# A change to a kernel

A Trainium2 kernel in Tile. Each change is traced through the code before it is run; then its result is given, and at the end why.

## The inputs

From the reference program:

~~~python
D_MODEL = 2048
BATCH = 1
SEQ = 512
DEPTH = 1
N_MIXERS = 4
D_FF = 4 * D_MODEL
NORM_EPS = 1e-6
FNET_GROUPS = 8
FNET_GC = D_MODEL // FNET_GROUPS
CONV_WIDTH = 31
GRID_W = 64
NA_HEADS = 16
NA_HEAD_DIM = D_MODEL // NA_HEADS
NA_WIN_H = 8
NA_WIN_W = 16
NA_QCOLS = 16
NA_KBAND = 2 * NA_WIN_W
S5_GC = 16
S5_GROUPS = D_MODEL // S5_GC
S5_STATE = 64
kernel_name = "hybrid_fnet_conformer_natten_s5_encoder"
~~~

The reference program's inputs, by name, type and shape:

~~~text
x: float32 [1, 512, 2048]
mix_norm: float32 [1, 2048]
fnet_w: float32 [1, 2048, 2048]
fnet_b: float32 [1, 2048]
conv_w_in: float32 [0, 2048, 4096]
conv_b_in: float32 [0, 4096]
conv_w_dw: float32 [0, 31, 2048]
conv_b_dw: float32 [0, 2048]
conv_ln_g: float32 [0, 2048]
conv_ln_b: float32 [0, 2048]
conv_w_out: float32 [0, 2048, 2048]
conv_b_out: float32 [0, 2048]
na_w_qkv: float32 [0, 2048, 6144]
na_q_gain: float32 [0, 128]
na_k_gain: float32 [0, 128]
na_rpb: float32 [0, 16, 15, 31]
na_w_o: float32 [0, 2048, 2048]
s5_w_in: float32 [0, 2048, 2048]
s5_a_re: float32 [0, 2, 128, 64]
s5_a_im: float32 [0, 2, 128, 64]
s5_log_dt: float32 [0, 2, 128]
s5_b_re: float32 [0, 2, 128, 64, 16]
s5_b_im: float32 [0, 2, 128, 64, 16]
s5_c_re: float32 [0, 2, 128, 16, 64]
s5_c_im: float32 [0, 2, 128, 16, 64]
s5_d: float32 [0, 128, 16]
s5_w_glu: float32 [0, 2048, 4096]
mlp_norm: float32 [1, 2048]
mlp_w1: float32 [1, 2048, 8192]
mlp_w2: float32 [1, 8192, 2048]
~~~

## The kernel

This version passes the check below.

~~~python
from contextlib import ExitStack
import numpy as np
import concourse.bass as bass
import concourse.tile as tile
from concourse import mybir
from concourse._compat import with_exitstack
F32 = mybir.dt.float32
F32R = mybir.dt.float32r
AF = mybir.ActivationFunctionType
ALU = mybir.AluOpType
P = 128
S = 512
D = 2048
DFF = 8192
G = 8
GC = D // G
EPS = 1e-6
NP = 258
NQ = 256
NT = P + 2 + P
NF = D // P
NE = 8
ZR = 40
AHEAD = 2
WARM = 10
WL0_AFTER = 11
FOLDS = (4, 5, 6, 7)
LOWS = (9, 9)
START = "zxc"
ADDED = (0, 1, 2)
SUM_AT = 5
HIGH0 = (6, 7)
SPLIT_WX = 11
X_COLS = 3
X_SPLIT = 5
HIGH1 = 2
LOW1 = (3, 3)
RAW_V = (0, 2, 4)
ORDERED = (mybir.EngineType.PE, mybir.EngineType.Activation, mybir.EngineType.DVE, mybir.EngineType.Pool)
NU = 64
BLK = 7 * 256
T1, T3, T2, T4, B11, B21, B22, B12 = range(8)
PRODUCTS = (("P1", 0, 0, B11), ("P2", 0, 1, B21), ("P4", 0, 2, T4), ("P6", 1, 2, T2), ("P7", 1, 0, T3), ("P5", 1, 1, T1), ("P3", 1, 3, B22))
ORTHO = 1.0 / float(np.sqrt(S * GC))
_A = np.arange(128)
_B = np.r_[128, 255:128:-1]
_GROUPS = np.arange(G)[:, None] * GC
_COLS = (_GROUPS[:, :, None] + np.stack([_A, _B])[None]).ravel()
_HALF = np.arange(128)
_FIRST = np.r_[_HALF, 128, 256 - _HALF[1:]]
_ORDER = np.r_[_FIRST, S - _FIRST[1:], 256]
_C1 = [("cc", P + 1), ("ss", P - 1)]
_C2 = [("tab", 4 * NT), ("zq", 1), ("sx", 1)]
_C3 = [("ex", G * P)]
def _offsets(parts):
    off, at = {}, 0
    for name, n in parts:
        off[name] = at
        at += n
    return off, at
def _constants():
    c = np.arange(P)
    odd = (c % 2).astype(np.float64)
    cc = np.cos(2 * np.pi * ((c[:, None] * c[None, :]) % GC) / GC)
    cc[0] = 1 - odd
    cc[:, 0] = 1 - odd
    ss = np.sin(2 * np.pi * ((c[:, None] * c[None, :]) % GC) / GC)
    c1 = [cc, odd[:, None], ss[:, 1:]]
    kp = np.r_[_HALF, 128, 0]
    kq = np.r_[128, _HALF[1:]]
    tabs = []
    for t in range(4):
        n = _ORDER.reshape(2, P, 2)[t // 2, :, t % 2, None]
        tabs += [np.cos(2 * np.pi * ((n * kp) % S) / S) * ORTHO, np.sin(2 * np.pi * ((n * kq) % S) / S) * ORTHO]
    zq = np.ones((P, 1))
    zq[0] = 0.0
    sx = np.where((np.arange(P)[:, None] % 16) < G, 1.0, -1.0)
    c2 = [*tabs, zq, sx]
    ex = np.zeros((P, G, P))
    for g in range(G):
        ex[g, g] = odd
        ex[32 + g, g] = odd
    c3 = [ex.reshape(P, G * P)]
    return [np.concatenate(v, 1).astype(np.float32) for v in ([np.eye(P)], c1, c2, c3)]
@with_exitstack
def fnet_mlp_kernel(ctx: ExitStack, tc, xt, xz, g2t, bt, wl, wx, w1, w2, c0, c1, c2, c3, act_d, out):
    nc = tc.nc
    small = ctx.enter_context(tc.tile_pool(name="small", bufs=1))
    wraw = ctx.enter_context(tc.tile_pool(name="wraw", bufs=2))
    wspl = ctx.enter_context(tc.tile_pool(name="wspl", bufs=2))
    tmp = ctx.enter_context(tc.tile_pool(name="tmp", bufs=1))
    mix = ctx.enter_context(tc.tile_pool(name="mix", bufs=2))
    ps = ctx.enter_context(tc.tile_pool(name="ps", bufs=8, space=bass.MemoryType.PSUM))
    keep = ctx.enter_context(tc.tile_pool(name="keep", bufs=1))
    def f32(t):
        return t.bitcast(F32)
    def bank():
        return ps.tile([P, 512], F32, name="ps")
    def load_w(src):
        raw = wraw.tile([P, D], F32, name="raw", tag="raw")
        nc.sync.dma_start(out=raw, in_=src)
        return raw
    def w_tiles():
        hi = wspl.tile([P, D], F32R, name="w_hi", tag="w_hi")
        lo = wspl.tile([P, D], F32R, name="w_lo", tag="w_lo")
        return hi, lo
    def split_w(raw, hi=None, lo=None):
        if hi is None:
            hi, lo = w_tiles()
        nc.scalar.copy(out=hi, in_=raw)
        nc.vector.tensor_tensor(out=lo, in0=raw, in1=f32(hi), op=ALU.subtract)
        return hi, lo
    def mm3(out_ps, l_hi, l_lo, r_hi, r_lo, start, stop):
        nc.tensor.matmul(out_ps, l_hi, r_hi, start=start, stop=False)
        nc.tensor.matmul(out_ps, l_hi, r_lo, start=False, stop=False)
        nc.tensor.matmul(out_ps, l_lo, r_hi, start=False, stop=stop)
    def rsqrt(v, r, y, t):
        nc.scalar.activation(out=t, in_=v, func=AF.Sqrt)
        nc.vector.reciprocal(out=y, in_=t)
        nc.vector.tensor_tensor(out=t, in0=y, in1=y, op=ALU.mult)
        nc.vector.tensor_tensor(out=t, in0=t, in1=v, op=ALU.mult)
        nc.vector.tensor_scalar(out=t, in0=t, scalar1=-0.5, scalar2=1.5, op0=ALU.mult, op1=ALU.add)
        nc.vector.tensor_tensor(out=r, in0=y, in1=t, op=ALU.mult)
        return r
    def in_program_order(first):
        info = mybir.DependencyInfo(mybir.DependencyClass.NoSync, mybir.DependencyReason.DATA)
        ahead = {}
        for ins in nc.cur_bb.bb.instructions[first:]:
            if ins.engine in ORDERED:
                if ins.engine in ahead:
                    tc.add_manual_dep(ins, ahead[ins.engine], info, reason="program order")
                ahead[ins.engine] = ins.name
    start = len(nc.cur_bb.bb.instructions)
    warm = small.tile([P, 1], F32, name="warm")
    nc.vector.memset(warm, 1.0)
    nc.scalar.activation(out=warm, in_=warm, func=AF.Sqrt)
    all_ones = small.tile([P, P], F32, name="all_ones")
    nc.vector.memset(all_ones, 1.0)
    idle_ps = bank()
    for _ in range(WARM):
        nc.tensor.matmul(idle_ps[:, :P], all_ones, all_ones, start=True, stop=True)
    sums = tmp.tile([P, D], F32, name="sums")
    c0_sb = small.tile([P, P + NF], F32, name="c0_sb")
    g2_sb = small.tile([P, NF], F32, name="g2_sb")
    b_sb = small.tile([P, NF], F32, name="b_sb")
    blk_a = ctx.enter_context(tc.tile_pool(name="blk_a", bufs=3, side="right"))
    def columns(n):
        t = blk_a.tile([P, 3602], F32R, name="cols", tag="blk_a")
        at = 0
        def take(w):
            nonlocal at
            at += w
            return t[:, at - w:at]
        return take
    take = [columns(i) for i in range(3)]
    p_hi = [take[0](NP) for g in range(G)]
    p_lo = [take[1](NP) for g in range(G)]
    qs = [take[g // 5](NQ) for g in range(15)] + [take[2](NQ)]
    q_hi, q_lo = qs[:G], qs[G:]
    xs = take[0](NP)
    wxs = take[2](D)
    ph = tc.alloc_tile_pool(name="ph", bufs=1, side="right")
    ph2 = tc.alloc_tile_pool(name="ph2", bufs=2, side="right")
    o1, n1 = _offsets(_C1)
    o2, n2 = _offsets(_C2)
    o3, n3 = _offsets(_C3)
    ident, g1_sb = c0_sb[:, :P], c0_sb[:, P:]
    c1_sb = ph.tile([P, n1], F32, name="c1_sb")
    c2_sb = ph.tile([P, n2], F32, name="c2_sb")
    ex_r = ph.tile([P, G * P], F32R, name="ex_r")
    x3 = [keep.tile([P, 3, S], F32, name="x3", tag="x3", bufs=5) for _ in range(5)]
    x1 = [x3[f // 3][:, f % 3] for f in range(NF - 1)] + [keep.tile([P, S], F32, name="x15", tag="x15")]
    xz_sb = ph.tile([P, 2 * S + 2], F32, name="xz_sb")
    z8 = ph.tile([P, S], F32R, name="z8")
    wx_raw = ph.tile([P, 256], F32, name="wx_raw")
    wx_hi = ph.tile([P, 256], F32R, name="wx_hi")
    wx_lo = ph.tile([P, 256], F32R, name="wx_lo")
    early_raw = []
    nc.sync.dma_start(out=c0_sb, in_=c0)
    nc.scalar.dma_start(out=x1[1], in_=xt[P:2 * P, :])
    for what in START:
        if what == "x":
            nc.sync.dma_start(out=x1[0], in_=xt[0:P, :])
        elif what == "z":
            nc.scalar.dma_start(out=xz_sb[0:ZR], in_=xz)
        elif what == "c":
            nc.sync.dma_start(out=c1_sb, in_=c1)
    for f in range(2, NF):
        nc.sync.dma_start(out=x1[f], in_=xt[f * P:(f + 1) * P, :])
        if f == WL0_AFTER:
            early_raw.append(load_w(wl[0]))
    nc.vector.memset(f32(ex_r), 0.0)
    nc.vector.memset(f32(z8), 0.0)
    nc.gpsimd.memset(f32(wxs), 0.0)
    nc.gpsimd.dma_start(out=ex_r[0:ZR], in_=c3[0:ZR, o3["ex"]:o3["ex"] + G * P])
    for t in [*p_hi, *p_lo, xs]:
        nc.gpsimd.memset(f32(t)[:, 257:NP], 0.0)
    nc.sync.dma_start(out=c2_sb, in_=c2)
    nc.sync.dma_start(out=wx_raw, in_=wx.rearrange("r (b c) -> (r b) c", b=8))
    early_raw.append(load_w(wl[1]))
    ccx = c1_sb[:, o1["cc"]:o1["cc"] + P + 1]
    ssx = c1_sb[:, o1["ss"]:o1["ss"] + P - 1]
    tab = c2_sb[:, o2["tab"]:o2["tab"] + 4 * NT]
    zq = c2_sb[:, o2["zq"]:o2["zq"] + 1]
    sx = c2_sb[:, o2["sx"]:o2["sx"] + 1]
    def chunk(v, t):
        return v.rearrange("p (h k q) -> p h q k", h=2, q=2)[:, t // 2, t % 2]
    H = D // 2
    raw = ph.tile([P, G, 4, 256], F32, name="raw")
    ms = ph.tile([P, 4, G], F32, name="ms")
    ones = ph.tile([P, 2], F32, name="ones")
    nc.vector.memset(ones, 1.0)
    nc.vector.memset(ms, 0.0)
    quads = [wspl.tile([P, D], F32, name=f"sq{i}", tag=("w_hi", "w_lo")[i]) for i in range(2)]
    added = [quads[i // 4][:, i % 4 * S:(i % 4 + 1) * S] for i in range(8)]
    def add_squares(g):
        if g in ADDED:
            i = 2 * ADDED.index(g)
            for k in (0, 1):
                if i + k:
                    nc.vector.tensor_tensor(out=added[0], in0=added[0], in1=added[i + k], op=ALU.add)
    def square_sums():
        vp = bank()[:, :8]
        for t in range(4):
            nc.tensor.matmul(vp[:, 2 * t:2 * t + 2], chunk(added[0], t), ones, start=True, stop=True)
        nc.vector.tensor_copy(out=ms[:, :, ADDED[0]], in_=vp.rearrange("p (t k) -> p t k", k=2)[:, :, 0])
    def transposes(g):
        if g in ADDED:
            return None
        tp = [bank(), bank()]
        for i in range(2):
            for t in range(4):
                o = (t % 2) * 256 + i * P
                nc.tensor.transpose(out=tp[t // 2][:, o:o + P], in_=chunk(x1[2 * g + i], t), identity=ident)
        return tp
    def squares(g, tp):
        if g in ADDED:
            i = 2 * ADDED.index(g)
            for k in (0, 1):
                nc.scalar.activation(out=added[i + k], in_=x1[2 * g + k], func=AF.Square)
            return
        for t in range(4):
            v = tp[t // 2][:, t % 2 * 256:t % 2 * 256 + 256]
            nc.scalar.activation(out=v, in_=v, func=AF.Square, accum_out=ms[:, t, g:g + 1])
    def fold_channels(g):
        xa, xb = x1[2 * g], x1[2 * g + 1]
        s = ph2.tile([P, S], F32, name="s", tag="s")
        ee = ph2.tile([P, S], F32, name="ee")
        oo = ph2.tile([P, S], F32, name="oo")
        ga = g1_sb[:, 2 * g:2 * g + 1]
        nc.scalar.mul(out=s, in_=xb, mul=g1_sb[:, 2 * g + 1:2 * g + 2])
        nc.vector.scalar_tensor_tensor(out=oo, in0=xa, scalar=ga, in1=s, op0=ALU.mult, op1=ALU.subtract)
        zeros = zero_rows() if g == 0 else iter([])
        next(zeros, None)
        nc.vector.scalar_tensor_tensor(out=ee, in0=xa, scalar=ga, in1=s, op0=ALU.mult, op1=ALU.add)
        next(zeros, None)
        return ee, oo
    def zero_rows():
        z0, z1 = xz_sb[0:ZR, 0:S], xz_sb[0:ZR, S:2 * S]
        nc.scalar.mul(out=z1, in_=z1, mul=xz_sb[0:ZR, 2 * S + 1:2 * S + 2])
        nc.vector.scalar_tensor_tensor(
            out=z0, in0=z0, scalar=xz_sb[0:ZR, 2 * S:2 * S + 1], in1=z1, op0=ALU.mult, op1=ALU.subtract
        )
        yield
        nc.scalar.copy(out=z8[0:ZR], in_=z0)
        nc.vector.tensor_tensor(out=z8[32:ZR], in0=z0[32:ZR], in1=f32(z8)[32:ZR], op=ALU.subtract)
        yield
    def channel_dft(g, ee, oo):
        banks = [bank(), bank()]
        for t in range(4):
            o = (t % 2) * 256 + P + 1
            nc.tensor.matmul(banks[t // 2][:, o:o + P - 1], chunk(oo, t), ssx, start=True, stop=True)
        yield
        for t in range(4):
            o = (t % 2) * 256
            pb = banks[t // 2]
            nc.tensor.matmul(pb[:, o:o + P + 1], chunk(ee, t), ccx, start=True, stop=False)
            nc.tensor.matmul(pb[:, o:o + P], chunk(z8, t), ex_r[:, g * P:(g + 1) * P], start=False, stop=True)
        yield banks
    def keep_raw(g, banks):
        for h in range(2):
            copy = nc.vector.tensor_copy if h == 0 and g in RAW_V else nc.scalar.copy
            copy(out=raw[:, g, 2 * h:2 * h + 2], in_=banks[h].rearrange("p (t k) -> p t k", t=2))
    def split_wx():
        nc.scalar.copy(out=wx_hi, in_=wx_raw)
        nc.vector.tensor_tensor(out=wx_lo, in0=wx_raw, in1=f32(wx_hi), op=ALU.subtract)
        for o, part in ((0, wx_hi), (32, wx_hi), (64, wx_lo)):
            nc.gpsimd.dma_start(out=wxs[o:o + 2 * G].rearrange("r (b c) -> r b c", b=8), in_=part)
    def scale_tables():
        mv = ph.tile([P, 4], F32, name="mv")
        nc.vector.reduce_sum(out=mv, in_=ms, axis=mybir.AxisListType.X)
        nc.vector.tensor_scalar(out=mv, in0=mv, scalar1=1.0 / D, scalar2=EPS, op0=ALU.mult, op1=ALU.add)
        r1 = rsqrt(mv, *(ph.tile([P, 4], F32, name=f"{v}1") for v in ("r", "y", "t")))
        for t in (1, 0, 2, 3):
            ts = tab[:, t * NT:(t + 1) * NT]
            if t % 3:
                nc.vector.tensor_scalar(out=ts, in0=ts, scalar1=r1[:, t:t + 1], scalar2=None, op0=ALU.mult)
            else:
                nc.scalar.mul(out=ts, in_=ts, mul=r1[:, t:t + 1])
    def parity_products(lhs, lo, width):
        bk = bank()
        outs = bk[:, 0:width], bk[:, width:2 * width]
        for odd in (1, 0):
            for t in (odd, 3 - odd):
                nc.tensor.matmul(outs[odd], lhs(t), tab[:, t * NT + lo:t * NT + lo + width], start=t < 2, stop=t >= 2)
        return outs
    def cos_columns(even, odd, tag="ee"):
        full = ph2.tile([P, NP], F32, name="full", tag=tag)
        nc.vector.tensor_tensor(out=full[:, 0:P], in0=even[:, 0:P], in1=odd[:, 0:P], op=ALU.add)
        nc.vector.tensor_tensor(out=full[:, P + 1:256], in0=even[:, 1:P], in1=odd[:, 1:P], op=ALU.subtract)
        nc.vector.tensor_tensor(
            out=full[:, P:257:P], in0=even[:, P:P + 2], in1=odd[:, P:P + 2], op=ALU.subtract
        )
        return full[:, :257]
    def sin_columns(even, odd):
        full = ph2.tile([P, NP], F32, name="full", tag="oo")
        nc.vector.tensor_tensor(out=full[:, 0:P], in0=odd, in1=even, op=ALU.add)
        nc.vector.tensor_tensor(out=full[:, P:256], in0=odd, in1=even, op=ALU.subtract)
        return full[:, :256]
    def odd_columns(odd_ps):
        odd = ph2.tile([P, P + 2], F32, name="odd", tag="odd", bufs=4)[:, :odd_ps.shape[1]]
        nc.scalar.copy(out=odd, in_=odd_ps)
        return odd
    def position_dft(g):
        cp = parity_products(lambda t: raw[:, g, t, 0:P], 0, P + 2)
        sp = parity_products(lambda t: raw[:, g, t, P:], P + 2, P)
        return cp, sp
    def position_columns(cp, sp):
        c_odd, s_odd = odd_columns(cp[1]), odd_columns(sp[1])
        return cos_columns(cp[0], c_odd), sin_columns(sp[0], s_odd)
    def position_split(g, fp, fq):
        nc.scalar.copy(out=p_hi[g][:, :257], in_=fp)
        nc.scalar.mul(out=q_hi[g], in_=fq, mul=zq)
        nc.vector.tensor_tensor(out=p_lo[g][:, :257], in0=fp, in1=f32(p_hi[g])[:, :257], op=ALU.subtract)
        nc.vector.scalar_tensor_tensor(out=q_lo[g], in0=fq, scalar=zq, in1=f32(q_hi[g]), op0=ALU.mult, op1=ALU.subtract)
    def fold_parts(raw_w, n):
        fw = sums[:, n % 2 * H:(n % 2 + 1) * H]
        nc.vector.tensor_tensor(out=fw, in0=raw_w[:, :H], in1=raw_w[:, H:], op=ALU.add)
        yield
        nc.vector.tensor_tensor(out=raw_w[:, :H], in0=raw_w[:, :H], in1=raw_w[:, H:], op=ALU.subtract)
        yield fw, raw_w[:, :H]
    def fold(f):
        if f < NF:
            return list(fold_parts(load_w(wl[f]), f))[1]
        return None
    def split_high(hi, src, parts=(0, 1)):
        w = src[0].shape[1]
        for i in parts:
            nc.scalar.copy(out=hi[:, i * w:(i + 1) * w], in_=src[i])
    def split_low(src, hi, lo, i):
        w = src[0].shape[1]
        cs = slice(i * w, (i + 1) * w)
        nc.vector.tensor_tensor(out=lo[:, cs], in0=src[i], in1=f32(hi[:, cs]), op=ALU.subtract)
    channels = {}
    pending = {}
    folded = {}
    w_split = {}
    folds = [fold_parts(v, n) for n, v in enumerate(early_raw)]
    def fold_step(i):
        v = next(folds[i // 2])
        if i % 2:
            folded[i // 2] = v
    def fillers(g):
        if g == SPLIT_WX:
            split_wx()
        for i in range(4):
            if g == FOLDS[i]:
                fold_step(i)
        if g == HIGH0[0]:
            w_split[0] = w_tiles()
        for i in range(2):
            if g == HIGH0[i]:
                split_high(w_split[0][0], folded[0], (i,))
        for i in range(2):
            if g == LOWS[i]:
                split_low(folded[0], *w_split[0], i)
    channels[0] = fold_channels(0)
    tps = {0: transposes(0)}
    dft0 = channel_dft(0, *channels.pop(0))
    next(dft0)
    tps[1] = transposes(1)
    for g in range(G):
        if g and g + 1 < G:
            tps[g + 1] = transposes(g + 1)
        if g + 1 < G:
            channels[g + 1] = fold_channels(g + 1)
        squares(g, tps.pop(g))
        if g == G - 1:
            scale_tables()
        if g >= AHEAD:
            keep_raw(g - AHEAD, pending.pop(g - AHEAD))
        add_squares(g)
        if g == SUM_AT and ADDED:
            square_sums()
        *_, pending[g] = dft0 if g == 0 else channel_dft(g, *channels.pop(g))
        fillers(g)
    fillers(8)
    for g in sorted(pending)[:-1]:
        keep_raw(g, pending.pop(g))
    fillers(9)
    banks_f = (bank(), bank())
    def linear_p(f, gs, mp):
        hi, lo = w_split[f]
        for g in gs:
            cs = slice(g * P, (g + 1) * P)
            mm3(mp[:, :NP], hi[:, cs], lo[:, cs], p_hi[g], p_lo[g], g == 0, False)
    def linear_x(f, mp):
        nc.tensor.matmul(mp[:, :NP], wxs[:, f * P:(f + 1) * P], xs, start=False, stop=True)
    def linear_q(f, gs, mq):
        hi, lo = w_split[f]
        for g in gs:
            cs = slice(H + g * P, H + (g + 1) * P)
            mm3(mq[:, :NQ], hi[:, cs], lo[:, cs], q_hi[g], q_lo[g], g == 0, g == G - 1)
    mp, mq = banks_f
    xcol = ph.tile([P, 4, 16, G], F32, name="xcol")
    src = raw[:, :, :, P].rearrange("p g t -> p t g").unsqueeze(2)
    pend = {g: position_dft(g) for g in range(2)}
    cols = {}
    for g in range(G + 1):
        if g < G:
            cols[g] = position_columns(*pend.pop(g))
        if g == 0:
            keep_raw(G - 1, pending.pop(G - 1))
            nc.vector.tensor_copy(out=xcol, in_=src.broadcast_to([P, 4, 16, G]))
        fillers(g + 10)
        if g == HIGH1:
            w_split[1] = w_tiles()
            split_high(w_split[1][0], folded[1], (0,))
        if g == HIGH1 + 1:
            split_high(w_split[1][0], folded[1], (1,))
        for i in range(2):
            if g == LOW1[i]:
                split_low(folded[1], *w_split[1], i)
        if g:
            position_split(g - 1, *cols.pop(g - 1))
        if g == X_COLS:
            full = cos_columns(even, odd_columns(odd), "s")
        if g == X_SPLIT:
            nc.scalar.mul(out=xs[:, :257], in_=full, mul=sx)
            nc.vector.scalar_tensor_tensor(
                out=xs[32:64, :257], in0=full[32:64], scalar=sx[32:64], in1=f32(xs)[32:64, :257], op0=ALU.mult, op1=ALU.subtract
            )
        if g + 2 < G:
            pend[g + 2] = position_dft(g + 2)
        if g == 0:
            even, odd = parity_products(lambda t: xcol[:, t].rearrange("p a b -> p (a b)"), 0, P + 2)
        if g:
            linear_p(0, [g - 1], mp)
            linear_q(0, [g - 1], mq)
        if g == G:
            linear_x(0, mp)
    nc.sync.dma_start(out=g2_sb, in_=g2t)
    nc.sync.dma_start(out=b_sb, in_=bt)
    ph2.release()
    ph.release()
    blk_b = ctx.enter_context(tc.tile_pool(name="blk_b", bufs=5, side="right"))
    def block(i):
        return (blk_a if i % 8 < 3 else blk_b).tile(
            [P, 2 * BLK], F32R, name="blk", tag="blk_a" if i % 8 < 3 else "blk_b"
        )
    total = bank()
    half = [None] * 9
    pairs = [None] * 8
    def squares_at(f):
        return half[min(f // 2, 6)][:, 2 * (f % 2):2 * (f % 2) + 2]
    def half_scaled(f):
        if f % 2 == 0:
            half[f // 2] = mix.tile([P, 8, 256], F32, name="halves", tag="mix")
        to = half[f // 2][:, B11:B12 + 1:B12 - B11] if f % 2 == 0 else half[f // 2][:, B21:B22 + 1]
        nc.scalar.mul(out=to, in_=x1[f].rearrange("p (t k) -> p t k", t=2), mul=g2_sb[:, f:f + 1])
    def square(f):
        nc.scalar.activation(out=squares_at(f), in_=x1[f].rearrange("p (t k) -> p t k", t=2), func=AF.Square)
    def add_square(f):
        nc.tensor.matmul(total, all_ones, squares_at(f), start=f == 0, stop=f == NF - 1)
    def sub(out, a, b):
        return nc.vector.tensor_tensor(out=out, in0=a, in1=b, op=ALU.subtract)
    def add(out, a, b):
        return nc.vector.tensor_tensor(out=out, in0=a, in1=b, op=ALU.add)
    def combine(t, made):
        w = t.shape[2]
        sub(made[:, T1:T3 + 1], t[:, B12].unsqueeze(1).broadcast_to([P, 2, w]), t[:, B11:B22 + 1:2])
        sub(made[:, T2], t[:, B11], made[:, T3])
        sub(made[:, T4], t[:, B21], made[:, T2])
    def make_pair(i):
        t = half[i]
        combine(t, t)
        pairs[i] = block(i + 3)
        hi, lo = (pairs[i][:, k * BLK:(k + 1) * BLK] for k in range(2))
        src = t[:, :B12].rearrange("p s k -> p (s k)")
        nc.scalar.copy(out=hi, in_=src)
        sub(lo, src, f32(hi))
    def evacuate(f, mp, mq):
        bf = b_sb[:, f:f + 1]
        xx = x1[f]
        both = bass.AP(tensor=mp.tensor, offset=mp.offset, ap=[mp.ap[0], (1, 2), (1, 256)])
        xv = xx.rearrange("p (t k) -> p t k", t=2)
        yield nc.vector.scalar_tensor_tensor(out=xv, in0=both, scalar=bf, in1=xv, op0=ALU.add, op1=ALU.add)
        yield nc.vector.tensor_tensor(out=xx[:, 1:256], in0=xx[:, 1:256], in1=mq[:, 1:256], op=ALU.subtract)
        yield nc.vector.tensor_tensor(out=xx[:, 256:511], in0=xx[:, 256:511], in1=mq[:, 1:256], op=ALU.add)
    raws = {}
    quads_of = {}
    def load_unit(n):
        if n < NU:
            raws[n] = load_w(w1[n])
    def prepare(n):
        if n >= NU:
            return
        r = raws.pop(n).rearrange("p (s k) -> p s k", s=4)
        c = sums.rearrange("p (s k) -> p s k", s=4)
        hi = [keep.tile([P, 3, S], F32R, name="a_hi", tag="x3", bufs=5), wspl.tile([P, 4, S], F32R, name="b_hi", tag="w_hi")]
        lo = [keep.tile([P, 3, S], F32R, name="a_lo", tag="x3", bufs=5), wspl.tile([P, 4, S], F32R, name="b_lo", tag="w_lo")]
        nc.scalar.copy(out=hi[0], in_=r[:, :3])
        sub(c[:, 0], r[:, 3], r[:, 0])
        add(c[:, 2], c[:, 0], r[:, 2])
        add(c[:, 1], r[:, 3], r[:, 2])
        sub(c[:, 3], r[:, 1], c[:, 2])
        yield
        nc.scalar.copy(out=hi[1], in_=c)
        sub(lo[0], r[:, :3], f32(hi[0]))
        sub(lo[1], c, f32(hi[1]))
        quads_of[n] = hi, lo
        yield
    def multiply(n, banks):
        hi, lo = quads_of.pop(n)
        u = n % 4
        for name, part, slot, mov in PRODUCTS:
            if u == 0:
                banks[name] = bank()
            for v in range(2):
                out_ps = banks[name][:, v * 256:(v + 1) * 256]
                for k in range(2):
                    cs = slice((2 * k + v) * P, (2 * k + v + 1) * P)
                    w_hi, w_lo = hi[part][:, slot, cs], lo[part][:, slot, cs]
                    b = pairs[2 * u + k]
                    m_hi, m_lo = b[:, mov * 256:(mov + 1) * 256], b[:, BLK + mov * 256:BLK + (mov + 1) * 256]
                    first, end = u == 0 and k == 0, u == 3 and k == 1
                    for i, (w, m) in enumerate(((w_hi, m_hi), (w_hi, m_lo), (w_lo, m_hi))):
                        nc.tensor.matmul(
                            out_ps, w, m, start=first and v == 0 and i == 0, stop=end and v == 1 and i == 2, skip_group_check=True
                        )
    def first_copy(banks, act):
        nc.scalar.copy(out=act[:, 0], in_=banks["P1"])
    def gather(banks, act):
        c11, c21, c22, c12 = (act[:, i] for i in range(4))
        add(c12, banks["P6"], c11)
        add(c11, banks["P2"], c11)
        add(c22, banks["P7"], c12)
        add(c21, banks["P4"], c22)
        add(c12, banks["P5"], c12)
        add(c22, banks["P5"], c22)
        add(c12, banks["P3"], c12)
    def activate(p, act, r2):
        for h in range(2):
            v = act[:, 2 * h:2 * h + 2].rearrange("p s (t k) -> p (s t) k", t=2)
            rr = r2[:, h * 256:(h + 1) * 256].unsqueeze(1).broadcast_to([P, 4, 256])
            nc.vector.scalar_tensor_tensor(out=v, in0=v, scalar=0.0, in1=rr, op0=ALU.max, op1=ALU.mult)
        nc.scalar.activation(out=act, in_=act, func=AF.Square)
        nc.scalar.dma_start(out=act_d[p].rearrange("p (s k) -> p s k", s=4), in_=act)
    folded[2] = fold(2)
    for f in range(NF):
        if f:
            mp, mq = bank(), bank()
            gs = range(G)
            linear_p(f, gs, mp)
            linear_x(f, mp)
            linear_q(f, gs, mq)
            add_square(f - 1)
        n = f + 2
        if n < NF:
            w_split[n] = w_tiles()
            split_high(w_split[n][0], folded[n])
        if f == NF - 1:
            unit = prepare(0)
            next(unit)
            next(unit)
        ev = evacuate(f, mp, mq)
        for i in range(2):
            next(ev)
            if n < NF:
                split_low(folded[n], *w_split[n], i)
        for _ in ev:
            pass
        if f < 14:
            half_scaled(f)
        square(f)
        nc.sync.dma_start(out=out[f * P:(f + 1) * P, :], in_=x1[f])
        if f + 3 < NF:
            folded[f + 3] = fold(f + 3)
        if f % 2 == 0 and 2 <= f < 12:
            make_pair(f // 2 - 1)
        if f == NF - 3:
            load_unit(0)
            load_unit(1)
    add_square(NF - 1)
    load_unit(2)
    def norm_scale():
        yt = mix.tile([P, 4, S], F32, name="yt", tag="mix")
        nc.vector.tensor_scalar(out=yt[:, 3], in0=total, scalar1=1.0 / D, scalar2=EPS, op0=ALU.mult, op1=ALU.add)
        return rsqrt(yt[:, 3], keep.tile([P, S], F32, name="r2", tag="x15"), yt[:, 1], yt[:, 2])
    loaded = {}
    ready = {}
    def load_act(p, t=None):
        if p < 16:
            loaded[p] = mix.tile([P, 4, S], F32, name="a_raw", tag="mix") if t is None else t
            nc.scalar.dma_start(out=loaded[p], in_=act_d[p].rearrange("p (s k) -> p s k", s=4))
    def split_act(p):
        if p >= 16:
            return
        src = loaded.pop(p)
        hi, lo = (block(2 * p + k + 3)[:, :4 * S].rearrange("p (s k) -> p s k", s=4) for k in range(2))
        nc.scalar.copy(out=hi, in_=src)
        sub(lo, src, f32(hi))
        ready[p] = hi, lo
    def positions(t, k):
        v = k % 2 * 256
        return t[:, 0:4:3, v:v + 256] if k < 2 else t[:, 1:3, v:v + 256]
    split2 = {}
    NG = 64
    def load2(m):
        if m < NG:
            raws[m] = load_w(w2[m])
    def prepare2(m):
        if m < NG:
            split2[m] = split_w(raws.pop(m))
    banks, act = {}, None
    done = None
    for n in range(NU):
        p, u = divmod(n, 4)
        if n:
            load_unit(n + 2)
        if n == NU - 2:
            load2(0)
        if n == NU - 1:
            load2(1)
            load_act(0, mix.tile([P, 4, S], F32, name="a_raw", tag="mix"))
            load_act(1, sums.rearrange("p (s k) -> p s k", s=4))
        unit = prepare(n + 1)
        next(unit, None)
        multiply(n, banks)
        if u == 3:
            act = mix.tile([P, 4, S], F32, name="act", tag="mix")
            first_copy(banks, act)
        next(unit, None)
        if n == 0:
            make_pair(5)
            half_scaled(14)
            half_scaled(15)
        if n == 1:
            make_pair(6)
            make_pair(7)
        if n == 2:
            r2 = norm_scale()
        if n == NU - 1:
            prepare2(0)
            split_act(0)
            split_act(1)
        if u == 0 and done:
            activate(*done, r2)
            done = None
        if u == 3:
            gather(banks, act)
            done = p, act
    activate(*done, r2)
    for m in range(NG):
        e, dp = divmod(m, 8)
        load2(m + 2)
        if dp in (0, 2):
            load_act(2 * e + 2 + dp // 2)
        prepare2(m + 1)
        if dp in (4, 6):
            split_act(2 * e + 2 + dp // 2 - 2)
        hi, lo = split2.pop(m)
        yp = [bank(), bank()]
        last = m == NG - 1
        order = [(k, u) for u in range(2) for k in range(8)] if last else [(k, u) for k in range(8) for u in range(2)]
        for k, u in order:
            cs = slice(k * 256 + u * P, k * 256 + (u + 1) * P)
            a_hi, a_lo = (positions(t, k % 4) for t in ready[2 * e + k // 4])
            mm3(yp[u], hi[:, cs], lo[:, cs], a_hi, a_lo, k == 0, k == 7)
        ys = keep.tile([P, 3, S], F32, name="ys", tag="x3", bufs=5)
        for u in range(2):
            nc.scalar.copy(out=ys[:, u], in_=yp[u])
            if last:
                nc.gpsimd.dma_start(out=out[(2 * dp + u) * P:(2 * dp + u + 1) * P, :], in_=ys[:, u], accum_op=ALU.add)
        if not last:
            to = out[2 * dp * P:(2 * dp + 2) * P, :].rearrange("(u p) s -> p u s", p=P)
            nc.gpsimd.dma_start(out=to, in_=ys[:, :2], accum_op=ALU.add)
    in_program_order(start)
def _quads(w):
    q = w.reshape(4, 2, 2, P, 16, 2, 2, P).transpose(4, 0, 3, 5, 2, 1, 6, 7)
    q = np.stack([q[:, :, :, 0, 0], q[:, :, :, 0, 1], q[:, :, :, 1, 1], q[:, :, :, 1, 0]], 3)
    return q.reshape(NU, P, D)
def kernel(**inputs):
    import concourse.bacc as bacc
    from concourse.bass_utils import run_bass_kernel_spmd
    x = np.asarray(inputs["x"])[0]
    wf = np.asarray(inputs["fnet_w"])[0][:, _COLS]
    w1 = np.asarray(inputs["mlp_w1"])[0][_COLS]
    w2 = np.asarray(inputs["mlp_w2"])[0][:, _COLS]
    g1 = np.asarray(inputs["mix_norm"])[0]
    xt = x.T[:, _ORDER]
    wf4 = wf.reshape(G, GC, NF, P)
    c0, c1, c2, c3 = _constants()
    xz = np.zeros((ZR, 2 * S + 2), x.dtype)
    for o in (0, 32):
        xz[o:o + G] = np.concatenate([xt[0::GC], xt[128::GC], g1[0::GC, None], g1[128::GC, None]], 1)
    arrays = {
        "xt": xt[_COLS],
        "xz": xz,
        "g2t": np.asarray(inputs["mlp_norm"])[0][_COLS].reshape(NF, P).T,
        "bt": np.asarray(inputs["fnet_b"])[0][_COLS].reshape(NF, P).T,
        "wl": np.stack([wf4[:, _A], wf4[:, _B]]).transpose(3, 2, 0, 1, 4).reshape(NF, P, D),
        "wx": np.concatenate([wf[0::GC], wf[128::GC]]),
        "w1": _quads(w1),
        "w2": w2.reshape(NE, 8, P, 8, 256).transpose(0, 3, 2, 1, 4).reshape(NE * 8, P, D),
        "c0": np.concatenate([c0, g1[_COLS].reshape(NF, P).T], 1),
        "c1": c1,
        "c2": c2,
        "c3": c3,
    }
    arrays = {f"in_{k}": np.ascontiguousarray(v) for k, v in arrays.items()}
    nc = bacc.Bacc("TRN2", target_bir_lowering=False, num_devices=1, dynamic_dma_scratch_size=4096)
    args = [
        nc.dram_tensor(k, v.shape, mybir.dt.from_np(v.dtype), kind="ExternalInput").ap()
        for k, v in arrays.items()
    ]
    args.append(nc.dram_tensor("act_d", (16, P, D), F32).ap())
    args.append(nc.dram_tensor("out_0", (D, S), F32, kind="ExternalOutput").ap())
    with tile.TileContext(nc) as tc:
        fnet_mlp_kernel(tc, *args)
    res = run_bass_kernel_spmd(nc, [arrays], core_ids=[0]).results[0]["out_0"]
    full = np.empty((S, D), np.float32)
    full[np.ix_(_ORDER, _COLS)] = res.T
    return full[None]
~~~

## The check

Each version is built for the chip and then run in the instruction-level simulator with its race detector on. The run must end, and the outputs must be finite and agree with the reference within bounds. A version can fail by a data race, a semaphore race, a deadlock, NaN or inf, wrong values, a read of memory that it has not written, or a refusal by the build. The simulator fills memory that was never written with NaN and refuses most reads of bytes that still belong to an earlier tile. Tile gives a tile its slot at its first write; tiles of one tag take their slots in the order in which the code first writes them, while other ready work may be reordered; a deadlock over slots is found when the kernel is built.

## Change 1, to the kernel above

~~~diff
--- before.py
+++ after.py
@@ -39,7 +39,7 @@
 ORDERED = (mybir.EngineType.PE, mybir.EngineType.Activation, mybir.EngineType.DVE, mybir.EngineType.Pool)
 NU = 64
 BLK = 7 * 256
-T1, T3, T2, T4, B11, B21, B22, B12 = range(8)
+T1, T3, B11, T4, T2, B21, B22, B12 = range(8)
 PRODUCTS = (("P1", 0, 0, B11), ("P2", 0, 1, B21), ("P4", 0, 2, T4), ("P6", 1, 2, T2), ("P7", 1, 0, T3), ("P5", 1, 1, T1), ("P3", 1, 3, B22))
 ORTHO = 1.0 / float(np.sqrt(S * GC))
 _A = np.arange(128)
@@ -459,36 +459,48 @@
             [P, 2 * BLK], F32R, name="blk", tag="blk_a" if i % 8 < 3 else "blk_b"
         )
     total = bank()
-    half = [None] * 9
     pairs = [None] * 8
-    def squares_at(f):
-        return half[min(f // 2, 6)][:, 2 * (f % 2):2 * (f % 2) + 2]
-    def half_scaled(f):
+    sq = [None] * NF
+    def square(f):
+        if f % 4 == 0:
+            tile4 = mix.tile([P, 4, S], F32, name="sq", tag="mix")
+            sq[f:f + 4] = [tile4[:, i] for i in range(4)]
+        nc.scalar.activation(out=sq[f], in_=x1[f], func=AF.Square)
+    def add_square(f):
+        for t in range(4):
+            nc.tensor.matmul(
+                total[:, 2 * t:2 * t + 2], sq[f][:, t * P:(t + 1) * P], all_ones[:, :2],
+                start=f == 0 and t == 0, stop=f == NF - 1 and t == 3, skip_group_check=True,
+            )
+    def split_pos(f):
         if f % 2 == 0:
-            half[f // 2] = mix.tile([P, 8, 256], F32, name="halves", tag="mix")
-        to = half[f // 2][:, B11:B12 + 1:B12 - B11] if f % 2 == 0 else half[f // 2][:, B21:B22 + 1]
-        nc.scalar.mul(out=to, in_=x1[f].rearrange("p (t k) -> p t k", t=2), mul=g2_sb[:, f:f + 1])
-    def square(f):
-        nc.scalar.activation(out=squares_at(f), in_=x1[f].rearrange("p (t k) -> p t k", t=2), func=AF.Square)
-    def add_square(f):
-        nc.tensor.matmul(total, all_ones, squares_at(f), start=f == 0, stop=f == NF - 1)
+            pairs[f // 2] = block(f // 2 + 3)
+        o = (B21 if f % 2 else B11) * 256
+        hi, lo = (pairs[f // 2][:, k * BLK + o:k * BLK + o + S] for k in range(2))
+        nc.scalar.mul(out=hi, in_=x1[f], mul=g2_sb[:, f:f + 1])
+        yield
+        nc.vector.scalar_tensor_tensor(out=lo, in0=x1[f], scalar=g2_sb[:, f:f + 1], in1=f32(hi), op0=ALU.mult, op1=ALU.subtract)
+        yield
     def sub(out, a, b):
         return nc.vector.tensor_tensor(out=out, in0=a, in1=b, op=ALU.subtract)
     def add(out, a, b):
         return nc.vector.tensor_tensor(out=out, in0=a, in1=b, op=ALU.add)
-    def combine(t, made):
-        w = t.shape[2]
-        sub(made[:, T1:T3 + 1], t[:, B12].unsqueeze(1).broadcast_to([P, 2, w]), t[:, B11:B22 + 1:2])
-        sub(made[:, T2], t[:, B11], made[:, T3])
-        sub(made[:, T4], t[:, B21], made[:, T2])
+    def combined(t):
+        return t[:, :6].rearrange("p (a b) k -> p a (b k)", a=2)[:, :, :S]
     def make_pair(i):
-        t = half[i]
-        combine(t, t)
-        pairs[i] = block(i + 3)
-        hi, lo = (pairs[i][:, k * BLK:(k + 1) * BLK] for k in range(2))
-        src = t[:, :B12].rearrange("p s k -> p (s k)")
-        nc.scalar.copy(out=hi, in_=src)
-        sub(lo, src, f32(hi))
+        t = mix.tile([P, 8, 256], F32, name="halves", tag="mix")
+        for f in (2 * i, 2 * i + 1):
+            to = t[:, B21:B22 + 1] if f % 2 else t[:, B11:B12 + 1:B12 - B11]
+            nc.scalar.mul(out=to, in_=x1[f].rearrange("p (t k) -> p t k", t=2), mul=g2_sb[:, f:f + 1])
+        sub(t[:, T1:T3 + 1], t[:, B12].unsqueeze(1).broadcast_to([P, 2, 256]), t[:, B11:B22 + 1:B22 - B11])
+        sub(t[:, T2], t[:, B11], t[:, T3])
+        sub(t[:, T4], t[:, B21], t[:, T2])
+        hi, lo = (combined(pairs[i][:, k * BLK:(k + 1) * BLK].rearrange("p (s k) -> p s k", k=256)) for k in range(2))
+        yield
+        nc.scalar.copy(out=hi, in_=combined(t))
+        yield
+        sub(lo, combined(t), f32(hi))
+        yield
     def evacuate(f, mp, mq):
         bf = b_sb[:, f:f + 1]
         xx = x1[f]
@@ -505,6 +517,9 @@
     def prepare(n):
         if n >= NU:
             return
+        if n < 4:
+            quads_of[n] = split_w(raws.pop(n))
+            return
         r = raws.pop(n).rearrange("p (s k) -> p s k", s=4)
         c = sums.rearrange("p (s k) -> p s k", s=4)
         hi = [keep.tile([P, 3, S], F32R, name="a_hi", tag="x3", bufs=5), wspl.tile([P, 4, S], F32R, name="b_hi", tag="w_hi")]
@@ -520,6 +535,21 @@
         sub(lo[1], c, f32(hi[1]))
         quads_of[n] = hi, lo
         yield
+    def multiply_plain(n, banks):
+        hi, lo = quads_of.pop(n)
+        for i, parts in enumerate(((0, 1), (3, 2))):
+            for v in range(2):
+                if n == 0:
+                    banks[i, v] = bank()
+                for k in range(2):
+                    for j, part in enumerate(parts):
+                        o = part * S + (2 * k + v) * P
+                        b = pairs[2 * n + k]
+                        at = (B21 if j else B11) * 256
+                        mm3(
+                            banks[i, v], hi[:, o:o + P], lo[:, o:o + P], b[:, at:at + S], b[:, BLK + at:BLK + at + S],
+                            n == 0 and k == 0 and j == 0, n == 3 and k == 1 and j == 1,
+                        )
     def multiply(n, banks):
         hi, lo = quads_of.pop(n)
         u = n % 4
@@ -549,8 +579,15 @@
         add(c12, banks["P5"], c12)
         add(c22, banks["P5"], c22)
         add(c12, banks["P3"], c12)
+    def gather_plain(banks, act, r2):
+        for i in range(2):
+            for v in range(2):
+                o = v * 256
+                to = act[:, 1:3, o:o + 256] if i else act[:, 0:4:3, o:o + 256]
+                two = [t.rearrange("p (t k) -> p t k", t=2) for t in (banks[i, v], r2)]
+                nc.vector.scalar_tensor_tensor(out=to, in0=two[0], scalar=0.0, in1=two[1], op0=ALU.max, op1=ALU.mult)
     def activate(p, act, r2):
-        for h in range(2):
+        for h in range(2 if p else 0):
             v = act[:, 2 * h:2 * h + 2].rearrange("p s (t k) -> p (s t) k", t=2)
             rr = r2[:, h * 256:(h + 1) * 256].unsqueeze(1).broadcast_to([P, 4, 256])
             nc.vector.scalar_tensor_tensor(out=v, in0=v, scalar=0.0, in1=rr, op0=ALU.max, op1=ALU.mult)
@@ -564,15 +601,14 @@
             linear_p(f, gs, mp)
             linear_x(f, mp)
             linear_q(f, gs, mq)
-            add_square(f - 1)
+        if f > 1:
+            add_square(f - 2)
         n = f + 2
         if n < NF:
             w_split[n] = w_tiles()
             split_high(w_split[n][0], folded[n])
         if f == NF - 1:
-            unit = prepare(0)
-            next(unit)
-            next(unit)
+            list(prepare(0))
         ev = evacuate(f, mp, mq)
         for i in range(2):
             next(ev)
@@ -580,23 +616,35 @@
                 split_low(folded[n], *w_split[n], i)
         for _ in ev:
             pass
-        if f < 14:
-            half_scaled(f)
+        pos = split_pos(f)
+        next(pos)
         square(f)
         nc.sync.dma_start(out=out[f * P:(f + 1) * P, :], in_=x1[f])
         if f + 3 < NF:
             folded[f + 3] = fold(f + 3)
-        if f % 2 == 0 and 2 <= f < 12:
-            make_pair(f // 2 - 1)
+        next(pos)
         if f == NF - 3:
             load_unit(0)
             load_unit(1)
+    add_square(NF - 2)
     add_square(NF - 1)
     load_unit(2)
     def norm_scale():
-        yt = mix.tile([P, 4, S], F32, name="yt", tag="mix")
-        nc.vector.tensor_scalar(out=yt[:, 3], in0=total, scalar1=1.0 / D, scalar2=EPS, op0=ALU.mult, op1=ALU.add)
-        return rsqrt(yt[:, 3], keep.tile([P, S], F32, name="r2", tag="x15"), yt[:, 1], yt[:, 2])
+        v, r, y, t = (small.tile([P, 4], F32, name=f"n{i}") for i in range(4))
+        nc.vector.tensor_scalar(
+            out=v, in0=total[:, 0:8:2], scalar1=1.0 / D, scalar2=EPS, op0=ALU.mult, op1=ALU.add
+        )
+        rsqrt(v, r, y, t)
+        wide = mix.tile([P, 4, S], F32, name="wide", tag="mix")[:, 0]
+        nc.scalar.copy(out=wide.rearrange("p (t k) -> p t k", t=4), in_=r.unsqueeze(2).broadcast_to([P, 4, P]))
+        yield
+        across = bank()
+        for i in range(4):
+            cs = slice(i * P, (i + 1) * P)
+            nc.tensor.matmul(across[:, cs], wide[:, cs], ident, start=True, stop=True)
+        r2 = keep.tile([P, S], F32, name="r2")
+        nc.scalar.copy(out=r2, in_=across)
+        yield r2
     loaded = {}
     ready = {}
     def load_act(p, t=None):
@@ -624,6 +672,7 @@
             split2[m] = split_w(raws.pop(m))
     banks, act = {}, None
     done = None
+    norm = norm_scale()
     for n in range(NU):
         p, u = divmod(n, 4)
         if n:
@@ -636,20 +685,21 @@
             load_act(1, sums.rearrange("p (s k) -> p s k", s=4))
         unit = prepare(n + 1)
         next(unit, None)
-        multiply(n, banks)
-        if u == 3:
+        if p:
+            multiply(n, banks)
+        else:
+            multiply_plain(n, banks)
+        if p and u == 3:
             act = mix.tile([P, 4, S], F32, name="act", tag="mix")
             first_copy(banks, act)
         next(unit, None)
         if n == 0:
-            make_pair(5)
-            half_scaled(14)
-            half_scaled(15)
+            next(norm)
         if n == 1:
-            make_pair(6)
-            make_pair(7)
-        if n == 2:
-            r2 = norm_scale()
+            r2 = next(norm)
+        if not p:
+            for _ in zip(make_pair(2 * n), make_pair(2 * n + 1)):
+                pass
         if n == NU - 1:
             prepare2(0)
             split_act(0)
@@ -658,7 +708,11 @@
             activate(*done, r2)
             done = None
         if u == 3:
-            gather(banks, act)
+            if p:
+                gather(banks, act)
+            else:
+                act = mix.tile([P, 4, S], F32, name="act", tag="mix")
+                gather_plain(banks, act, r2)
             done = p, act
     activate(*done, r2)
     for m in range(NG):
~~~

### Trace

1. The hunks, in order.
 - Constants: the slot order becomes T1=0, T3=1, B11=2, T4=3, T2=4, B21=5, B22=6, B12=7.
 - Helpers: `half`, `half_scaled` and `combine` go. `square` writes a [P,4,S] `mix` tile per four f. `add_square` writes eight columns of `total`. `split_pos` allocates `pairs[f // 2]` with `block(f // 2 + 3)` and writes two slots each of hi and lo. `make_pair` becomes a generator over a fresh `mix` tile.
 - `prepare` takes a plain `split_w` for n < 4. `multiply_plain` uses four PSUM banks; `gather_plain` fills `act`; `activate` skips its loop at p = 0.
 - f loop: `add_square` lags by two, and `split_pos(f)` runs in every iteration, f = 0 to 15.
 - `norm_scale` becomes a generator with `small` tiles, a `wide` mix tile, an `across` bank, and `r2` as its own `keep` tile.
 - n loop: the plain path for p = 0, and pairs combined in twos at n = 0..3.

2. Slot layout. An even f writes columns 512..1023 (slots 2 and 3), and an odd f writes 1280..1791 (slots 5 and 6, the end of BLK = 1792). `multiply_plain` reads `at = B11*256` = 512 or `B21*256` = 1280, width 512, so it finds what was written. `combined` takes slots 0,1 and 3,4, exactly T1,T3 and T4,T2. B12's temporary place in slot 3 is overwritten by T4 only after the plain products. The step `B22 - B11` = 4 picks slots 2 and 6, so T1 = B12-B11 and T3 = B12-B22 as before. The layout is sound.

3. Weights. `_quads` orders the parts as (b1,a2) = (0,0), (0,1), (1,1), (1,0). The plain path reads parts (0,1) for i = 0 and (3,2) for i = 1, with j = a2 choosing the even or odd f. `(2 * k + v) * P` matches the inner order, and `pairs[2 * n + k]` matches f//2. `gather_plain` sends i = 0 to act slots 0,3 and i = 1 to 1,2, as `positions` reads them.

4. Are the bits of `total` right? Only f = 0, t = 0 has start. The Trainium skill's PSUM page says `first_mm` clears the bank's bits over the quadrants written, and a later matmul without it overwrites where the bit is clear. So t = 1..3 overwrite at f = 0 and add afterwards. Each output puts position t*128+p on partition p, and columns 0,2,4,6 give v. In `across`, wide.T @ ident yields r of position n on every row. The four starts share a bank but nothing accumulates across them, so the values hold.

5. Space, since `r2` adds 2048 bytes.
 - Left side: small about 1248, wraw 16384, wspl 32768, tmp 8192, mix 16384, keep 32768; sum 107744.
 - Right side: blk_a 3*3602*4 = 43224, blk_b 5*14336 = 71680; sum 114904. The earlier `ph` and `ph2`, about 67.9 KB, are smaller than blk_b.
 - Old total 222648. With 2048 and at most 128 for n0..n3 it is 224824, against 229376 - 4096 = 225280. It fits by 456 bytes before any padding of blk_a (72 more). Any further reservation by the builder is not shown.

6. Mix slots (two). sq0 A, sq4 B, sq8 A, sq12 B, wide A, halves0 B, halves1 A. halves1 is written by ACT at n = 0 and needs `wide` released by the `across` matmuls of n = 1. On PE these follow `multiply_plain(1)`, whose weights were split at n = 0 before `wide`. PE needs nothing later on ACT, so this stall ends.

7. x1 lifetimes. `prepare(4)` takes x3 tiles 0 and 1 at n = 3, whose readers `make_pair(0..2)` ended by n = 1. `prepare(5)` takes tiles 2 and 3, read until `make_pair(5)` at n = 2. `prepare(6)` takes tile 4, read until n = 3. x15 is no longer reused. These close.

8. Block slots: when is each pair first written, and is a slot free? `block(i)` chooses `blk_a if i % 8 < 3 else blk_b`.
 - f = 0: block(3), blk_b. f = 2, 4, 6: block(4), (5), (6). f = 8: block(7), blk_b, the fifth and last blk_b slot.
 - f = 10: `pairs[5] = block(8)`, and 8 % 8 = 0, so tag blk_a with bufs=3.
 The old code made only pairs 0..4 inside the f loop (`2 <= f < 12`), and pair 5 came at n = 0, after the loop.

9. Who holds blk_a? `take = [columns(i) for i in range(3)]` puts three tiles on tag blk_a, filling all three slots. take[0] carries p_hi, q_hi[0..4] and xs; take[1] carries p_lo and five q parts; take[2] carries the last q parts and wxs. `linear_p`, `linear_x` and `linear_q` read all three in every iteration to f = 15. No slot is freed until the PE work of f = 15.

10. Can the f = 10 write be postponed? It is `nc.scalar.mul(out=hi, in_=x1[f], ...)`, forced by `next(pos)` at f = 10. `in_program_order(start)` chains every ACT instruction to the previous one, Activation being in `ORDERED`. At f = 11, ACT must run `split_high(w_split[13][0], folded[13])`, which comes after that mul in the chain. PE needs `w_split[13]` for `linear_p(13, ...)`, and PE is chained too, so f = 15 lies behind f = 13.

11. The cycle: ACT mul at f = 10 waits for a blk_a slot; the slot waits for PE's reads at f = 15; these wait for PE at f = 13; that waits for the ACT copy issued at f = 11, behind the mul. Blk_a and blk_b are separate pools, so a free place elsewhere cannot serve block(8). No alternate schedule escapes, since the chain forbids moving the mul.

12. Weighing. The numeric rework traces correctly, and the space fits narrowly. The slot cycle at f = 10 is certain on every schedule and would be found while slots are allocated, before simulation. The forecast is a deadlock over blk_a.

Verdict before the run: it deadlocks (chance of passing: 3 in 100).

### Result

The version deadlocked.

~~~text
DeadlockException: Deadlock detected!
Tile blk_1490 (needed by I-1491, InstActivation from kernel.py::480) is waiting for a slot of tag 'blk_a' of pool 'blk_a' (bufs=3); all of that tag's slots are held by cols_100, cols_101, cols_99.
Tile raw_1640 (needed by I-1641, InstDMACopy from kernel.py::101) is waiting for a slot of tag 'raw' (without tag= or offset=, a tile's tag is its name) of pool 'wraw' (bufs=2); all of that tag's slots are held by raw_1494, raw_1566.
If the tiles on a line above must be live at the same time, raise bufs= for their tag or give some of them another tag.
  line 783, in kernel: with tile.TileContext(nc) as tc:
~~~

## Trying a fix

Steps 8 to 11 found it: blk_1490, first written by I-1491, is `block(8)` at f = 10, and cols_99, cols_100 and cols_101 fill bufs=3. raw_1640 is queued behind that. Pairs 5, 6 and 7 must first be written after the last `linear_p`, `linear_x` and `linear_q`.

~~~diff
--- before.py
+++ after.py
@@ -617,15 +617,17 @@
         for _ in ev:
             pass
-        pos = split_pos(f)
-        next(pos)
+        pos = split_pos(f) if f < 10 else iter([])
+        next(pos, None)
         square(f)
         nc.sync.dma_start(out=out[f * P:(f + 1) * P, :], in_=x1[f])
         if f + 3 < NF:
             folded[f + 3] = fold(f + 3)
-        next(pos)
+        next(pos, None)
         if f == NF - 3:
             load_unit(0)
             load_unit(1)
     add_square(NF - 2)
+    for f in range(10, NF):
+        list(split_pos(f))
     add_square(NF - 1)
     load_unit(2)
~~~

Pairs 0 to 4 fill the five blk_b slots; pairs 5 to 7 now wait only for PE work of f = 15, whose weights come from earlier ACT work. `multiply_plain(2)` first reads pair 5, and x1[10] to x1[15] stay live until their `make_pair`. Remaining risks are the narrow SBUF total and the mix slot that halves1 takes from `wide`, which frees at n = 1. Both trace as sound, so a pass is likely. Chance of passing: 87 in 100.

The patched version passed the check.

The run confirms that the slot cycle is gone and that `wide` in a mix slot closes as step 6 traced; it was not run on a chip. It does not test the edits of the patch, which stand in one hunk, apart. The patch cures the fault and gives up splitting x1[10] to x1[15] inside the f loop beside the linear products. Pair 7 is first needed by `multiply_plain(3)`, so the later splits could also stand in the n loop.

## Why change 1 failed

A tile needs a free slot of its tag at its first write, and `in_program_order(start)` forbids later ACT or PE work from overtaking. The first rule is Tile's; the second is the kernel's own chain. Before the change the f loop built only pairs 0 to 4, and `make_pair(5)` came at n = 0, after PE's reads of the columns had been issued.

On a chip. The build stops while the instructions are being ordered, so no program exists and nothing reaches a chip.

The trace in hindsight. The forecast of a deadlock was right, and steps 8 to 11 decided it.

The space doubt of step 5 is settled by the run: the patched version keeps the separate `r2` tile and the same pools, and builds. The layout, weight and norm arithmetic of steps 2 to 4 is kept there and passes. The mix order of step 6 is kept as well, with `wide` in a mix slot and halves1 behind it, and it neither deadlocks nor races in the check. The x1 lifetimes of step 7 hold with the later splits too.

To carry over. When a change moves a tile's first write earlier, compute which tag each index selects, list the holders of its slots, and check whether their last readers depend, through data or through enforced program order, on that write or on work queued behind it.
